# A change to a kernel

A Trainium2 kernel in raw Bass. Each change is traced through the code before it is run; then its result is given, and at the end why.

## The inputs

From the reference program:

~~~python
D_MODEL = 1024
BATCH = 1
SEQ = 512
DEPTH = 2
MIX_WIDTH = D_MODEL
MLA_WIDTH = D_MODEL // 2
SGU_WIDTH = D_MODEL // 4
POOL_WIDTH = D_MODEL // 4
MLA_HEADS = 4
V_HEAD = MLA_WIDTH // MLA_HEADS
QK_NOPE = 64
QK_ROPE = 32
QK_HEAD = QK_NOPE + QK_ROPE
Q_LORA = D_MODEL // 4
KV_LORA = D_MODEL // 8
ROPE_THETA = 10000.0
Q_BLOCK = 128
SGU_HEADS = 4
SGU_HEAD_DIM = SGU_WIDTH // SGU_HEADS
CHUNK = 128
POOL_WINDOWS = (2, 4, 8, 16)
POOL_GROUPS = len(POOL_WINDOWS)
POOL_GROUP_DIM = POOL_WIDTH // POOL_GROUPS
IN_WIDTH = Q_LORA + KV_LORA + QK_ROPE + 2 * SGU_WIDTH + POOL_WIDTH
FFN_HIDDEN = -(-8 * D_MODEL // (3 * 256)) * 256
EPS = 1e-6
HG_HEADS = 4
HG_HEAD_DIM = 128
HG_DIM = HG_HEADS * HG_HEAD_DIM
GLA_HEADS = 4
GLA_DK = 64
GLA_DV = 128
GLA_KDIM = GLA_HEADS * GLA_DK
GLA_VDIM = GLA_HEADS * GLA_DV
GLA_RANK = 16
GLA_TAU = 16.0
LA_CHUNK = 64
NSA_HEADS = 8
NSA_KV_GROUPS = 2
NSA_REP = NSA_HEADS // NSA_KV_GROUPS
NSA_DH = 64
NSA_DIM = NSA_HEADS * NSA_DH
SLC_BLK = 64
def setup_inputs(seed=0):
    out = dict(first_inputs(seed))
    for name, value in second_inputs(seed + 1).items():
        if name != "x":
            out[name + "_2"] = value
    return out
def setup_inputs(seed=0):
    import zlib
    import numpy as np
    out = dict(_drawn_inputs(seed))
    spreads = {}
    factors = {'g_mix_norm': 3.57,
     'g_q_lat': 8.0,
     'g_kv_lat': 4.229,
     'g_q_head': 7.56,
     'g_k_head': 8.0,
     'g_sgu_v': 26.944,
     'b_spatial': 8.0,
     'g_out_mla': 6.026,
     'g_out_sgu': 8.0,
     'g_out_pool': 8.0,
     'g_ffn_norm': 6.457,
     'norm1_g_2': 4.216,
     'hg_lb_2': 8.0,
     'hg_norm_g_2': 44.994,
     'gla_b_2': 4.319,
     'gla_norm_g_2': 43.733,
     'cmp_pos_k_2': 157.688,
     'cmp_pos_v_2': 123.098,
     'cmp_w1_k_2': 10.016,
     'cmp_w2_k_2': 9.751,
     'norm2_g_2': 19.251,
     'final_norm_g_2': 25.788,
     'cmp_w1_v_2': 2.724}
    for name, (base, spread) in spreads.items():
        noise = np.random.default_rng([zlib.crc32(name.encode()), seed]).standard_normal(out[name].shape)
        drawn = base * np.exp(spread * noise) if base else spread * noise
        out[name] = __import__('jax').numpy.asarray(drawn.astype(out[name].dtype))
    for name, factor in factors.items():
        out[name] = (out[name] * factor).astype(out[name].dtype)
    return out
~~~

## The kernel

This version passes the check below. Parts that the changes do not touch are left out, as marked.

~~~python
import math
from contextlib import ExitStack
import numpy as np
import concourse.bass as bass
from concourse import mybir
F32 = mybir.dt.float32
F32R = mybir.dt.float32r
I32 = mybir.dt.int32
U32 = mybir.dt.uint32
ACT = mybir.ActivationFunctionType
ALU = mybir.AluOpType
AX_X = mybir.AxisListType.X
P = 128
T = 512
# ... lines 15 to 33 left out
def columns(spec):
    out, at = {}, 0
    for name, n in spec:
        out[name] = slice(at, at + n)
        at += n
    return out, at
CONST, NCONST = columns([
# ... lines 41 to 53 left out
    def __init__(self, sem, per, start=0):
        self.sem, self.per, self.start = sem, per, start
    def __call__(self, n, k):
        return self.sem, n * self.per + (self.start + k)
def build(nc, xT, pos, wstream, params, const, outT):
    ctx = ExitStack()
    with ctx:
# ... lines 61 to 90 left out
        bank = [ctx.enter_context(nc.psum_tensor(f"bank{i}", [P, T], F32)) for i in range(8)]
# ... lines 92 to 117 left out
        TURN0 = [(PT0[g[0]], sum(NT - st for st in g) * P) for g in TURNS]
        sq = view(W0 + 5120, 2, T)
        m1 = {name: view(at, *dims) for name, at, dims in [
# ... lines 121 to 129 left out
        m2 = {}
        at = 0
        for name, dims in [("hq", (4, T)), ("hk", (4, T)), ("hlf", (4, T)), ("hv", (NT, T)), ("hy", (4, T)),
                           ("gq", (2, T)), ("gk", (2, T)), ("glf", (2, T)), ("gv", (NT, T)), ("gy", (4, T)),
                           ("nv", (NT, 256)), ("gate", (NT, 24)), ("hid", (126,)), ("kc", (62,)), ("vc", (128,)),
                           ]:
            m2[name] = view(at, *dims)
            at += int(np.prod(dims))
        assert at <= W0, at
        m2["nq"] = view(0, 4, T)
# ... lines 140 to 145 left out
        nprobT = [view(W0 + 5120, 1280), view(6144, 1280)]
# ... lines 147 to 166 left out
        branch_raw = [m2[name][:, c, :] for name in ("hy", "gy", "nq") for c in range(4)]
# ... lines 168 to 189 left out
        EARLY = 6
        OWN = ZS + EARLY - BY_SCALAR
        MERGE = [("gate", n) for n in range(EARLY, 12)] + [("branch", n) for n in range(6)] + \
# ... lines 193 to 305 left out
        ns_t = later(at_t, 48)
        ns_o = later(at_o, 32)
        ns_od = later(lat_n, 16)
# ... lines 309 to 351 left out
        mg_c = later(mx_sd, EARLY + 1)
# ... lines 353 to 362 left out
        no_y = signal("nsa_out_copied", 4)
# ... lines 364 to 379 left out
        def raw_block(i):
            return m2["nq"][:, i - 1, :] if 1 <= i < 5 else {0: m2["ck"][:, 0, :], 5: m2["ks"][:, 0, :], 6: raw_kw}[i]
        def lin_value(head, s):
            v = m2["hv"] if head < 4 else m2["gv"]
            return v[:, s, (head % 4) * P:(head % 4 + 1) * P]
        def lin_gate(head):
            return (m2["hy"] if head < 4 else m2["gy"])[:, head % 4, :]
        def pair(w):
            return w // 2, w % 2
        def steps_of(w):
            return [step for step in range(NT * w + 2 if w else 0, NT * w + 6) if step < 8 * NT]
        def pair_bank(step, e):
            return bank[2 + 2 * (step % 2) + e]
        def halves(a, m, which):
            return a.rearrange("p (g two m) -> p g two m", two=2, m=m)[:, :, which, :]
        def ends(a, m, which):
            v = a.rearrange("p (g two m) -> p g two m", two=2, m=m)[:, :, which, m - 1:m]
            return v.broadcast_to([P, T // (2 * m), m])
        def compact(a, m):
            return a.rearrange("p (g m) -> p g m", m=m)
        def diagonal(s):
            flat = ST[s].rearrange("p a b -> p (a b)")
            return [flat[:, 640 * i:640 * i + P] for i in range(NT)]
        def diag4(s):
            off = W0 + 2048 * s
            return arena[:, off:off + 2560].rearrange("p (a b) -> p a b", b=640)[:, :, 0:P]
        Y = {}
        order = [("hi", 4, 0), ("gv", 4, 4), ("nv", 2, 8), ("low", 1, 10), ("hf", 4, 11),
                 ("gdec", 2, None), ("hq", 4, 15), ("hog", 4, 19), ("gog", 4, 23), ("gk", 2, 27), ("gq", 2, 29),
                 ("nq", 4, 31), ("nkc", 1, 35), ("nks", 1, 36), ("nkw", 1, 37), ("nvc", 1, 38)]
        for name, n, tile in order:
            for i in range(n):
                Y[name, i] = (len(Y), tile)
        YKEYS = list(Y)
        YN = 41
        FILLERS = YKEYS[BEFORE:]
        FILL = {}
        for u in range(6):
            levels = (0, 1, 3, 4, 5, 6, 7, 8) if u < 4 else (1, 2, 3, 4, 5, 6, 7, 8)
            FILL |= {(u, v): (FILLERS[2 * u + n // 4], n % 4) for n, v in enumerate(levels)}
        def tile_of(key):
            return Y[key][1] + key[1]
        def split_done(l, s):
            if BY_SCALAR <= s < ZS + EARLY:
                return w2_l(l, 2 * (s - BY_SCALAR) + 2)
            return w2_split(l, s + 1 if s < ZS else s + 1 - OWN)
        def stream_tile(s):
            return s if s < ZS else GATE_TILE[s - ZS]
# ... lines 428 to 434 stand in the diff
            if i < 2:
                return mg_mm(l, EARLY - 1 + i)
            kind, n = MERGE[i - 2]
            return mg_mm(l, n + 1) if kind == "gate" else br_mm(l, 2 * n + 2)
        def cmp_bank(hd):
            return bank[(2, 0)[hd % 2]]
        def y_bank(g):
            return bank[(g + 1) % 3 if g < BEFORE else g % 2]
        def pv_bank(head):
            return bank[(7, 2)[head % 2]]
        def tile_in(l, base, per, t):
            return slot[t % RING], l * (16 * per // RING) + 16 * ((base + t) // RING + 1)
        FREE1 = [(w1_split, k + 1) for k in range(6)] + [(z_mm, 9), (z_mm, 16)] + \
                [(w1_split, 7 + k) for k in range(4 + ND)] + ["pad"]
        FREE2 = [(w2_split, k + 1) for k in range(BY_SCALAR)] + [(w2_l, 2 * k + 2) for k in range(ZS - BY_SCALAR)]
        for t in range(39, 49):
            FREE2.append((ch_mm, HIDDEN_TILE.index(t) + 1) if t in HIDDEN_TILE else
                         (w2_l, 2 * (ZS - BY_SCALAR + GATE_TILE.index(t)) + 2))
        FREE2 += [(w2_split, BY_SCALAR + i + 1) for i in range(NMERGE + ND)]
        assert len(FREE1) == MIX1_TILES and len(FREE2) == MIX2_TILES, (len(FREE1), len(FREE2))
        @block.sync
        def _(sp):
            def load(t, r):
                sp.dma_start(ring[:, r, :],
                             wstream[bass.ds(t, 1)].rearrange("a p n -> p (a n)")).then_inc(slot[r], 16)
            def params_in(n):
                sp.dma_start(par[:, :], params[bass.ds(n, 1)].rearrange("a p n -> p (a n)")).then_inc(s_par.sem, 16)
            def layer(l, nf, base, per, free):
                mix = len(free)
                def wait_product(t):
                    if t < 0:
                        sp.wait_ge(*w_split(nf, t + 1))
                    elif t < mix:
                        if free[t] == "pad":
                            sp.wait_ge(*tile_in(l, base, per, t))
                        else:
                            sem, k = free[t]
                            sp.wait_ge(*sem(l, k))
                    else:
                        sp.wait_ge(*w_split(nf, t - mix + 1))
                for t in range(RING, mix + 2 * RING):
                    wait_product(t - RING)
                    load(l * per + (base + t), t % RING)
                sp.wait_ge(*f_ready(nf, ND))
# ... lines 479 to 483 left out
            def next_layer(nf, at):
                for t in range(RING):
                    sp.wait_ge(*w_split(nf, t - RING + 1))
                    load(at + t, t)
# ... lines 488 to 512 left out
        def _(pe):
            def product(out, lhsT, rhs, start=True, stop=True):
                return pe.matmul(out, lhsT, rhs, start=start, stop=stop)
            ALL = slice(0, P)
            def token_sums(b, parts):
                for m in range(NT):
                    for i, (a, rows) in enumerate(parts):
                        last = product(b[:, m:m + 1], a[rows, m * P:m * P + P], C("ones", rows)[:, 0:1],
# ... lines 521 to 532 left out
            def spread_heads(b, r, first, n):
                rows = P // n
                for m in range(NT):
                    for e in range(n):
                        col = 4 * m + first + e
                        last = product(b[rows * e:rows * e + rows, m * P:m * P + P],
                                       r[:, col:col + 1].broadcast_to([P, rows]), C("ident"))
                return last
            def block_product(out, pair_, k, hi, lo, start, stop):
                ks = slice(k * P, k * P + P)
                product(out, pair_[0][:, ks], hi, start, False)
                product(out, pair_[0][:, ks], lo, False, False)
                return product(out, pair_[1][:, ks], hi, False, stop)
            def token_tile(pair_, blocks, cols, outs, coming=None):
                for n, k in enumerate(blocks):
# ... lines 548 to 551 left out
                    for m in range(NT):
                        ts = slice(m * P, m * P + P)
                        product(outs[m], u_hi[k][:, ts], pair_[0][:, ws], k == 0 and m % per_bank == 0, False)
                        product(outs[m], u_hi[k][:, ts], pair_[1][:, ws], False, False)
                        last = product(outs[m], u_lo[k][:, ts], pair_[0][:, ws], False,
                                       k == ND - 1 and m % per_bank == per_bank - 1)
                return last
            def halves_product(out, w, k, hi, lo, start, stop):
                ks = slice(k * P, k * P + P)
                product(out, w_hi[:, w, ks], hi, start, False)
                product(out, w_hi[:, w, ks], lo, False, False)
                return product(out, w_lo[:, w, ks], hi, False, stop)
# ... lines 564 to 632 left out
            def mixer1(l):
# ... lines 634 to 636 left out
                def dense(g, s, blocks=range(ND)):
                    if 0 in blocks:
                        pe.wait_ge(*w1_split(l, s + 1 if g else 0))
                        z_wait(g)
                    for k in blocks:
# ... lines 642 to 646 left out
                    if ND - 1 in blocks:
# ... lines 648 to 654 left out
                def lat_sum(i):
                    blocks = ((0, 1), (2,))[i]
                    pe.wait_ge(*z_sq(l, blocks[-1] + 1))
                    token_sums(bank[3 + i], [(m1["sqlat"][:, c, :], ALL) for c in blocks]).then_inc(lat_ss.sem, 1)
# ... lines 659 to 661 left out
                def head_sum(i):
                    pe.wait_ge(*hd_sq(l, (3, 5)[i]))
                    parts = ((0, 0), (1, 1), (2, 2)) if i == 0 else ((3, 0), (4, 1))
                    for m in range(NT):
                        for n, (c, ind) in enumerate(parts):
                            last = product(bank[6][:, 4 * m:4 * m + 4], m1["hsq"][:, c, m * P:m * P + P],
                                           C("ind")[:, 4 * ind:4 * ind + 4], n == 0, n == len(parts) - 1)
                    last.then_inc(hd_ss.sem, 1)
                def rotate(i):
                    pe.wait_ge(*hd_n(l, 3 * i + 3))
                    product(bank[(5, 3)[i]][:, :], C("rot1"), (qx, kx)[i][:, 2, :]).then_inc(hd_rot.sem, 1)
# ... lines 673 to 689 left out
                for i in range(3):
                    z_wait(6 + i)
                    for c in range(2):
                        at = c * 384 + i * P
                        last = product(bank[(6 + i) % 3][:, :], ring[:, 6 % RING, at:at + P], m1["qlat"][:, c, :],
# ... lines 695 to 698 left out
                for i in range(2):
                    z_wait(9 + i)
                    product(bank[(9 + i) % 3][:, :], ring[:, 7 % RING, i * P:i * P + P], m1["kvlat"])\
                        .then_inc(z_mm.sem, 1)
                def value(m):
                    g = (11, 12, 14, 15)[m]
                    z_wait(g)
                    product(bank[g % 3][:, :], m1["kvlat"][:, m * P:m * P + P],
# ... lines 707 to 729 left out
                def score_pair(w):
                    for t in range(NT):
# ... lines 732 to 736 left out
                        for e in range(2):
                            rows = slice(64 * e, 64 * e + 64)
                            product(outs[e], qx[rows, w, t * P:t * P + P], kx[rows, w, 0:n], True, False)
                        for e in range(2):
                            rows = slice(32 * (2 * w + e), 32 * (2 * w + e) + 32)
                            last = product(outs[e], qx[rows, 2, t * P:t * P + P], kx[rows, 2, 0:n], False, True)
                        last.then_inc(at_s.sem, 1)
                def turn_pair(w, g):
                    if g == 0:
                        pe.wait_ge(*at_c(l, w + 1))
                    for e in range(2):
# ... lines 748 to 750 left out
                        for st in TURNS[g]:
                            at = PT0[st] - TURN0[g][0]
                            for t in range(st, NT):
                                off = PS0[t] + st * P
                                last = pe.transpose(bank[e][:, at + (t - st) * P:at + (t - st + 1) * P],
                                                    nprob[w][e][:, off:off + P], C("ident"))
                        last.then_inc(at_t.sem, 1)
                def pooled(b):
# ... lines 759 to 761 left out
                    product(pool_bank(b)[:, :], par[:, PAR1["w_pool"]][:, b * P:b * P + P],
                            m1["win_m"][:, b, :]).then_inc(pl_mm.sem, 1)
                def pv_pair(w):
# ... lines 765 to 767 left out
                    for st in (0, 1, 3, 2):
                        if w and st == 3:
                            pooled(1)
                        pe.wait_ge(*at_o(l, 6 * w + 2 * (0, 1, 2, 1)[st] + 2))
                        for e in range(2):
                            c = (2 * w + e) * P
                            last = product(bank[2 + e][:, st * P:T], m1["V"][:, st, c:c + P],
                                           aprobT[e][:, PT0[st]:PT0[st] + (NT - st) * P], st == 0, st == 2)
# ... lines 776 to 785 left out
                def gated(b):
                    for hh in range(2):
                        hd = 2 * b + hh
                        for m in range(NT):
                            last = product(bank[4 + b][64 * hh:64 * hh + 64, m * P:m * P + P],
# ... lines 791 to 820 left out
                def out_part(j, part, b):
                    blocks = ((4, 5, 6, 7), (0, 1, 2, 3))[part]
                    for k in blocks:
                        last = block_product(b[:, :], weights1(10 + j), k, mix_hi[k], mix_lo[k],
                                             k == blocks[0], k == blocks[-1])
# ... lines 826 to 847 left out
            def mixer2(l):
                def project(key, part=None):
# ... lines 850 to 854 left out
                    if name == "gdec":
                        pe.wait_ge(*y_out(l, Y["low", 0][0] + 1))
                        last = product(b[:, :], par[0:16, PAR2["w_gla"]][:, i * P:i * P + P], ropec[0:16, :])
                    elif name in ("hi", "gv"):
# ... lines 859 to 864 left out
                    elif name == "nv":
# ... lines 866 to 871 left out
                    else:
# ... lines 873 to 878 left out
                        for k in range(ND) if part is None else (2 * part, 2 * part + 1):
# ... lines 880 to 882 left out
                            product(out, hi_[:, ks], h_hi[:, k, :], k == 0, False)
                            product(out, hi_[:, ks], h_lo[:, k, :], False, False)
                            last = product(out, lo_[:, ks], h_hi[:, k, :], False, k == ND - 1)
                    if part in (None, 3):
                        last.then_inc(y_mm.sem, 1)
                for key in YKEYS[:BEFORE]:
# ... lines 889 to 891 left out
                    elif key == ("hi", 2):
                        norm_spread(2 * l + 4)
                    elif key == ("hf", 0):
                        pe.wait_ge(*y_out(l, Y["low", 0][0] + 1))
                        for m in range(NT):
                            last = product(bank[3][:, m * 24:(m + 1) * 24], ropes[32:56, m * P:m * P + P],
# ... lines 898 to 900 left out
                for u, q, k, lf, heads in LIN:
                    for v in range(10):
# ... lines 903 to 920 left out
                        elif v == 8:
# ... lines 922 to 926 left out
                        for n, (to, ks_, qs) in enumerate(parts):
                            for g, (head, lo, hi) in enumerate(heads):
                                i = product(bank[3 + (group + g) % 4][:, to], kv[lo:hi, ks_], qv[lo:hi, qs])
# ... lines 930 to 946 left out
                def rotation(i):
# ... lines 948 to 951 left out
                    product(rotation_bank(i)[:, :], C("rot2"), raw_block(i)).then_inc(rp_mm.sem, 1)
                def hidden(n):
# ... lines 954 to 956 left out
                    elif n == 2:
# ... lines 958 to 961 left out
                    for p in range(8 * (n % 2), 8 * (n % 2) + 8):
                        at = p % 8 * 2 * (T // 16) + p // 8
                        last = product(b[:, 0:3 * NCMP], ring[:, t % RING, (p % 8) * P:(p % 8) * P + P],
                                       data[:, :, at:at + NCMP], p == 0, p == 15)
                    last.then_inc(ch_mm.sem, 1)
                def early_gate(r, blocks=range(ND)):
                    if 0 in blocks:
                        pe.wait_ge(*split_done(l, ZS + r))
                        if r >= 2:
                            pe.wait_ge(*mg_c(l, r - 1))
                        elif r == 1:
                            pe.wait_ge(*lo_o(l, 7))
                    for k in blocks:
                        last = halves_product(bank[6 + r % 2][:, :], r % 2, k, h_hi[:, k, :], h_lo[:, k, :],
                                              k == 0, k == ND - 1)
                    if ND - 1 in blocks:
# ... lines 978 to 993 left out
                for i in range(4):
                    for g in range(2):
                        last = product(bank[5][32 * i:32 * i + 32, g * 64:g * 64 + 64], m2["hid"][:, 62 + g * 31:94 + g * 31],
# ... lines 997 to 1004 left out
                product(bank[4][:, 0:62], par[:, PAR2["w2_k"]], m2["hid"][:, 0:62]).then_inc(cc_mm.sem, 1)
                early_gate(2, range(4, ND))
                def cmp_scores(p):
                    if p:
                        pe.wait_ge(*cs_m(l, 2 * p))
                    for t in range(NT):
                        for e in range(2):
                            rows, g = slice(64 * e, 64 * e + 64), p // 2
                            last = product(cmp_bank(e)[:, t * NCMP:(t + 1) * NCMP],
                                           m2["nq"][rows, p, t * P:t * P + P],
                                           m2["kc"][rows, g * NCMP:(g + 1) * NCMP])
                            if t == NT - 1:
                                last.then_inc(cs_mm.sem, 1)
                def cmp_turn(p):
                    pe.wait_ge(*cs_p(l, p + 1))
                    for hd in (2 * p, 2 * p + 1):
                        if hd >= 2:
                            pe.wait_ge(*cs_o(l, hd - 1))
                        for t in range(NT):
                            last = pe.transpose(bank[4 + hd % 2][0:NCMP, t * P:t * P + P],
                                                cm[p % 2][:, hd % 2, t * NCMP:(t + 1) * NCMP], C("ident"))
                        last.then_inc(cs_t.sem, 1)
                pe.wait_ge(*cc_o(l, 2))
                pe.wait_ge(*rp_o(l, 8))
                cmp_scores(0)
                cmp_scores(1)
                early_gate(3)
                early_gate(4, range(4))
                cmp_turn(0)
                cmp_scores(2)
                cmp_turn(1)
                cmp_scores(3)
                early_gate(4, range(4, ND))
                early_gate(5)
                cmp_turn(2)
                cmp_turn(3)
                pe.wait_ge(*mg_c(l, EARLY))
                pe.wait_ge(*rp_o(l, 16))
                def pair_scores(steps):
                    for step in steps:
                        w, t = step // NT, step % NT
                        j, win = pair(w)
                        keys = (m2["ks"], m2["kw"])[win]
                        if step >= 2:
                            pe.wait_ge(*ns_m(l, step - 1))
                        for e in range(2):
                            rows = slice(64 * e, 64 * e + 64)
                            last = product(pair_bank(step, e)[:, 0:(t + 1) * P], m2["nq"][rows, j, t * P:t * P + P],
                                           keys[rows, j // 2, 0:(t + 1) * P])
                        last.then_inc(ns_s.sem, 1)
                def pair_turn(w, g):
                    if not 0 <= w < 8:
                        return
# ... lines 1058 to 1094 stand in the diff
                        last.then_inc(ns_v.sem, 1)
                def lin_spread(hd):
                    if hd >= 4:
                        pe.wait_ge(*lo_n(l, hd - 3))
                    spread(bank[2 + hd % 4], four(lo_rstd, hd)).then_inc(lo_rs.sem, 1)
                def merge_gate(i, n, blocks=range(ND)):
# ... lines 1101 to 1110 stand in the diff
                                              k == 0, k == ND - 1)
                    if ND - 1 in blocks:
                        last.then_inc(mg_mm.sem, 1)
                def merge_branches(i, n):
                    pe.wait_ge(*w2_split(l, BY_SCALAR + i + 1))
                    for r in (2 * n, 2 * n + 1):
                        if r < 3:
                            pe.wait_ge(*lo_n(l, 8))
                            pe.wait_ge(*yb_r(l, 4 * r + 4))
                        else:
                            pe.wait_ge(*br_m(l, r - 2))
                        for c in range(4):
                            y = 4 * (r % 3) + c
                            last = halves_product(branch_bank(r)[:, :], i % 2, 4 * (r % 2) + c, branch_hi[y],
                                                  branch_lo[y], c == 0, c == 3)
                        last.then_inc(br_mm.sem, 1)
                pe.wait_ge(*cs_o(l, 8))
                pair_scores(steps_of(0))
                merge_gate(0, EARLY, range(4))
                for w in range(1, 9):
                    steps = steps_of(w)
                    pair_scores(steps[0:2])
                    pair_turn(w - 2, 1)
                    pair_turn(w - 2, 2)
                    if w == 1:
                        merge_gate(0, EARLY, range(4, ND))
                    if w == 8:
                        pe.wait_ge(*ns_m(l, 32))
                        pe.wait_ge(*lo_rc(l, 1))
                        for hd in range(4):
                            lin_spread(hd)
                    pair_pv(w - 2, (0, 1, 3, 2))
                    pair_scores(steps[2:4])
                    pair_turn(w - 1, 0)
                for g, part in enumerate(((0, 1, 2), (3, 4, 5), (6, 7))):
                    if g > 0:
                        pair_turn(7, g)
                    merge_gate(1, EARLY + 1, part)
                pair_pv(7, (0, 1, 3, 2))
                for hd in range(4, 8):
                    lin_spread(hd)
                for i, (kind, n) in enumerate(MERGE):
                    if kind == "branch":
                        merge_branches(i, n)
                    elif i > 1:
# ... lines 1156 to 1158 left out
            def lin_pv(l, head):
# ... lines 1160 to 1166 left out
                for st in range(NT):
                    last = product(pv_bank(head)[:, st * P:T], lin_value(head, st), ST[head % 2][:, st, st * P:T],
                                   st == 0, st == NT - 1)
# ... lines 1170 to 1183 left out
        def _(po):
# ... lines 1185 to 1192 left out
            def mixer1(l):
                for s in range(10 + ND):
# ... lines 1195 to 1198 left out
                    elif 4 <= s < 8:
                        po.wait_ge(*z_mm(l, s - 1))
                    elif s in (8, 9):
# ... lines 1202 to 1204 left out
                    elif s in (10, 11):
# ... lines 1206 to 1208 left out
                    elif s >= 12:
# ... lines 1210 to 1219 left out
            def mixer2(l):
                def split(s, it=0, clear=None):
# ... lines 1222 to 1227 left out
                    elif 4 <= s < 17:
                        po.wait_ge(*y_mm(l, s - 1))
                    elif s >= 17:
                        po.wait_ge(y_mm.sem, l * y_mm.per + it * 6 + (y_mm.start + s + 1))
                    halves(ring[:, s % RING, :], weights2(s), w2_h, l * w2_h.per + it * 6 + (w2_h.start + s + 1), w2_split)
                def split_merge(i):
# ... lines 1234 to 1237 left out
                    elif i == 2:
# ... lines 1239 to 1253 left out
            def ffn(l, nf, base, mix, per):
                def split(s, it=0):
# ... lines 1256 to 1260 left out
                    elif s < 2 * FB + 2:
# ... lines 1262 to 1296 left out
        def _(sc):
# ... lines 1298 to 1302 left out
            def front(n, nf, first=False):
                if not first:
                    sc.wait_ge(*s_par(nf, 16))
                for j in range(ND):
# ... lines 1307 to 1309 left out
                    elif j % 2 == 0:
# ... lines 1311 to 1314 left out
                    sc.activation(bank[j][:, :], x[:, j, :], ACT.Copy, scale=g)
                    sc.activation(u_hi[j], x[:, j, :], ACT.Copy, scale=g).then_inc(u_h.sem, 1)
# ... lines 1317 to 1321 left out
            def ffn(n, nf, gains, nsq):
                for j in range(ND):
                    sc.wait_ge(*x_ready(n, j + 1))
                    sc.activation(h_hi[:, j, :], x[:, j, :], ACT.Copy, scale=gains[:, j:j + 1]).then_inc(h_h.sem, 1)
# ... lines 1326 to 1329 left out
                sc.activation(rstd[:, 0, :], bank[6][:, :], ACT.Copy).then_inc(n_rp.sem, 1)
# ... lines 1331 to 1337 left out
            def mixer1(l):
# ... lines 1339 to 1341 left out
                def copy_z(g, dst, square=None, rows=ALL, done=None):
# ... lines 1343 to 1345 left out
                    sc.activation(dst, z_bank(g)[:, :], ACT.Copy).then_inc(z_out.sem, 1)
# ... lines 1347 to 1354 left out
                for b in range(2):
# ... lines 1356 to 1358 left out
                    sc.activation(m1["v"][:, 2 * b:2 * b + 2, :].rearrange("p a b -> p (a b)"), bank[1 + b][:, :],
                                  ACT.Copy).then_inc(z_out.sem, 1)
# ... lines 1361 to 1378 left out
                for m in range(NT):
                    sc.activation(m1["v"][:, m, :], m1["v"][:, m, :], ACT.Copy, scale=sg_rstd[:, m:m + 1])\
# ... lines 1381 to 1390 left out
                def copy_pair(w, g):
                    at, n = TURN0[g]
                    if w and g == 0:
                        sc.wait_ge(*at_v(l, 1))
                    for e in range(2):
                        sc.wait_ge(*at_t(l, 6 * w + 2 * g + e + 1))
                        sc.activation(aprobT[e][:, at:at + n], bank[e][:, 0:n], ACT.Copy).then_inc(at_o.sem, 1)
# ... lines 1398 to 1400 left out
                def out_high(c):
                    sc.activation(mix_hi[c], bank[2 + c % 2][:, :], ACT.Copy, scale=par[:, PAR1["g_out"]][:, c:c + 1])\
# ... lines 1403 to 1418 left out
                for b in range(2):
# ... lines 1420 to 1422 left out
                    sc.activation(mix[:, 6 + b, :], pool_bank(b)[:, :], ACT.Copy, scale=col).then_inc(pl_o.sem, 1)
# ... lines 1424 to 1436 left out
                for c in range(4, ND):
                    sc.wait_ge(*mx_n(l, c - 3))
                    sc.activation(mix_hi[c], mix[:, c, :], ACT.Copy).then_inc(wo_h.sem, 1)
# ... lines 1440 to 1442 left out
                sc.activation(rstd[:, 1, :], bank[5][:, :], ACT.Copy).then_inc(mx_c.sem, 1)
            def mixer2(l):
                def copy_out(key):
# ... lines 1446 to 1448 left out
                    if name in ("hi", "gv"):
                        sc.wait_ge(*y_mm(l, 4 if name == "hi" else 8))
                        src = bank[i + (0 if name == "hi" else 4)]
                        sc.activation(m2["hv" if name == "hi" else "gv"][:, i, :], src[:, :], ACT.Copy,
                                      scale=rstd4[:, i:i + 1]).then_inc(y_out.sem, 1)
                        return
                    if name == "nv":
                        sc.wait_ge(*y_mm(l, 10))
                        for m in (2 * i, 2 * i + 1):
                            last = sc.activation(m2["nv"][:, m, :], bank[i][:, (m % 2) * 256:(m % 2) * 256 + 256],
                                                 ACT.Copy, scale=rstd4[:, m:m + 1])
# ... lines 1460 to 1465 left out
                    elif name == "low":
                        sc.activation(ropes[32:56, :], b[32:56, :], ACT.Sigmoid)
                        last = sc.activation(ropec[0:16, :], b[0:16, :], ACT.Copy)
                    elif name == "gdec":
# ... lines 1470 to 1472 left out
                    elif name in ("hq", "hog", "gog"):
                        last = sc.activation(m2[{"hq": "hq", "hog": "hy", "gog": "gy"}[name]][:, i, :], b[:, :], ACT.Silu)
                    elif name in ("gq", "nq"):
                        last = sc.activation(m2[name][:, i, :], b[:, :], ACT.Copy, scale=0.125)
                    else:
# ... lines 1478 to 1481 left out
                        if name == "nvc":
                            last = sc.activation(by_residue(dst), by_token(b[:, :]), ACT.Copy)
                        else:
                            last = sc.activation(dst, b[:, :], ACT.Copy)
                    last.then_inc(y_out.sem, 1)
                def high(n, half):
# ... lines 1488 to 1493 left out
                    sc.activation(weights2(s)[0][:, c], ring[:, t % RING, c], ACT.Copy).then_inc(w2_a.sem, 1)
                def gate_copy(r):
                    sc.wait_ge(*mg_mm(l, r + 1))
                    sc.activation(m2["sig0"][:, r, :], bank[6 + r % 2][:, :], ACT.Copy).then_inc(mg_c.sem, 1)
                norm_std(2 * l + 4)
                for j in range(ND):
                    sc.wait_ge(*hn(l, j + 1))
                    sc.activation(h_hi[:, j, :], low_part[:, j, :], ACT.Copy).then_inc(hh_t.sem, 1)
# ... lines 1502 to 1504 left out
                sc.activation(m2["gate"].rearrange("p m n -> p (m n)"), bank[3][:, 0:NT * 24], ACT.Copy)
# ... lines 1506 to 1535 left out
                def out_sum(hd):
                    sc.wait_ge(*lo_ss(l, hd + 1))
                    sc.activation(four(lo_var, hd), pv_bank(hd)[:, 0:NT], ACT.Copy).then_inc(lo_o.sem, 1)
# ... lines 1539 to 1573 left out
                sc.activation(lo_std, lo_var, ACT.Sqrt, bias=eps(ALL), scale=1 / P).then_inc(lo_sd.sem, 1)
                def cmp_hidden(kv):
                    b = bank[5 - kv]
                    sc.wait_ge(*ch_mm(l, 2 * kv + 2))
                    sc.activation(small[:, 40 + kv:41 + kv], b[:, 2 * NCMP:2 * NCMP + 1], ACT.Copy).then_inc(ch_b.sem, 1)
                    sc.wait_ge(*ch_b(l, kv + 1))
                    sc.activation(m2["hid"][:, 62 * (1 - kv):62 * (1 - kv) + 62], b[:, 0:62], ACT.Gelu_apprx_tanh,
                                  bias=small[:, 40 + kv:41 + kv]).then_inc(ch_g.sem, 1)
                def cmp_exp(p):
                    sc.wait_ge(*cs_d(l, p + 1))
                    sc.activation(cm[p % 2], cm[p % 2], ACT.Exp).then_inc(cs_e.sem, 1)
                def cmp_copy(hd):
                    sc.wait_ge(*cs_t(l, hd + 1))
                    rows = slice(32 * (hd % 4), 32 * (hd % 4) + NCMP)
                    sc.activation(m2["cmpT"][rows, hd // 4, :], bank[4 + hd % 2][0:NCMP, :], ACT.Copy).then_inc(cs_o.sem, 1)
                gate_copy(0)
                cmp_hidden(0)
                high(12, 0)
                high(12, 1)
                gate_copy(1)
                sc.wait_ge(*cc_mm(l, 1))
                sc.activation(m2["vc"], bank[5][:, 0:P], ACT.Copy).then_inc(cc_o.sem, 1)
                cmp_hidden(1)
                high(13, 0)
                high(13, 1)
                sc.wait_ge(*cc_mm(l, 2))
                sc.activation(m2["kc"], bank[4][:, 0:62], ACT.Copy).then_inc(cc_o.sem, 1)
                gate_copy(2)
                cmp_exp(0)
                cmp_exp(1)
                high(14, 0)
                high(14, 1)
                gate_copy(3)
                for hd in range(2):
                    cmp_copy(hd)
                high(15, 0)
                high(15, 1)
                for hd in range(2, 4):
                    cmp_copy(hd)
                cmp_exp(2)
                gate_copy(4)
                cmp_exp(3)
                gate_copy(5)
                for hd in range(4, 8):
# ... lines 1618 to 1624 stand in the diff
                            sc.wait_ge(*ns_m(l, NT * w + t + 1))
                            for e in range(2):
                                c = 8 * (w % 2) + 4 * e + t
                                p_ = nprob[w % 3][e][:, PS0[t]:PS0[t] + (t + 1) * P]
                                last = sc.activation(p_, p_, ACT.Exp, bias=small[:, c:c + 1], scale=-1.0,
                                                     accum_out=small[:, 16 + c:17 + c])
                            last.then_inc(ns_e.sem, 1)
                    if w == 1:
                        sc.wait_ge(*mg_mm(l, EARLY + 1))
                        sc.activation(gate_raw, gate_bank(EARLY)[:, :], ACT.Copy).then_inc(mg_c.sem, 1)
                    if 1 <= w < 9:
                        if w >= 2:
                            sc.wait_ge(*ns_v(l, w - 1))
                        if w >= 3 and w % 2 == 1:
                            pair_out((w - 3) // 2)
                        for g in range(2):
                            at, n = TURN0[g]
                            for e in range(2):
                                sc.wait_ge(*ns_t(l, 6 * (w - 1) + 2 * g + e + 1))
                                sc.activation(nprobT[e][:, at:at + n], bank[6 + e][:, 0:n], ACT.Copy)\
                                    .then_inc(ns_o.sem, 1)
                pair_out(3)
                for n in range(EARLY + 1):
                    sc.wait_ge(*mg_c(l, n + 1))
                    raw, out = (m2["sig0"][:, n, :],) * 2 if n < EARLY else (gate_raw, m2["sig"][:, 0, :])
                    sc.activation(out, raw, ACT.Sigmoid).then_inc(mg_s.sem, 1)
                sc.wait_ge(*mg_s(l, EARLY + 1))
                for c in range(12):
                    sc.wait_ge(*(lo_n(l, c + 1) if c < 8 else no_y(l, c - 7)))
                    sc.activation(branch_hi[c], branch_raw[c], ACT.Copy).then_inc(yb_h.sem, 1)
                def gate_out(n):
                    sc.wait_ge(*mg_mm(l, n + 1))
                    if n >= 2 * EARLY:
                        sc.wait_ge(*br_m(l, n - 5))
                    sc.activation(m2["sig"][:, n % 6, :], gate_bank(n)[:, :], ACT.Sigmoid).then_inc(mg_s.sem, 1)
                def merged_high(j):
                    sc.wait_ge(*br_a(l, 2 * j + 2))
                    sc.activation(m_hi[j], m2["m"][:, j, :], ACT.Copy).then_inc(wo_h.sem, 1)
                for n in range(EARLY + 1, 24):
                    gate_out(n)
                    if n == 17:
                        for j in range(4):
                            merged_high(j)
                    elif n == 20:
# ... lines 1669 to 1693 left out
        def _(ve):
# ... lines 1695 to 1726 left out
            def ffn(n, nf, last=False):
# ... lines 1728 to 1752 left out
                for j in range(ND):
# ... lines 1754 to 1757 left out
                    elif last and j > 1:
# ... lines 1759 to 1966 left out
            def mixer2(l):
# ... lines 1968 to 1999 left out
                def place(v, group0, heads):
                    for n, (hd, _, _) in enumerate(heads):
# ... lines 2002 to 2009 left out
                        at = CONST["ident"].start + v * P
                        if v == 0:
                            mask = cst[:, at:at + P].unsqueeze(1).broadcast_to([P, NT, P])
                            last = mul(diag4(hd % 2), b[:, :].rearrange("p (a b) -> p a b", a=NT), mask)
                        elif v < 8:
                            m = 1 << (v - 1)
                            n = P // (2 * m)
                            mask = cst[:, at:at + P].rearrange("p (g two m) -> p g two m", two=2, m=m)[:, :, 1, :]
# ... lines 2018 to 2022 left out
                        elif v == 8:
# ... lines 2024 to 2100 left out
                def rope(i):
# ... lines 2102 to 2111 left out
                    if 1 <= i < 5:
                        add(m2["nq"][:, i - 1, :], ropec, ropes).then_inc(rp_o.sem, 1)
# ... lines 2114 to 2141 left out
                    mul(cm_rec, cm_rec, C("validcmp").unsqueeze(1).broadcast_to([P, 2, NT])).then_inc(cs_n.sem, 1)
                    ve.wait_ge(*cs_n(l, 4 * p + 3))
                    mul(cm_rec, cm_rec, gates[:, 2 * p:2 * p + 2, :, 0]).then_inc(cs_n.sem, 1)
                    ve.wait_ge(*cs_n(l, 4 * p + 4))
                    mul(c, c, per_tile(cm_rec)).then_inc(cs_p.sem, 1)
                rope(0)
                lows(11)
                for i in range(1, 5):
                    rope(i)
                ve.wait_ge(*lo_sd(l, 1))
                ve.reciprocal(lo_rstd, lo_std).then_inc(lo_rc.sem, 1)
                ve.memset(mask[:, 0:3 * P], 0.0).then_inc(ns_z.sem, 1)
                ve.tensor_copy(mask[:, 3 * P:4 * P], C("negdiag")).then_inc(ns_z.sem, 1)
                lows(12)
                rope(5)
                lows(13)
                cmp_shift(0)
                cmp_shift(1)
                cmp_norm(0)
                lows(14)
                cmp_norm(1)
                rope(6)
                cmp_shift(2)
                lows(15)
                cmp_shift(3)
                cmp_norm(2)
                cmp_norm(3)
                def pair_scale(w):
                    j, win = pair(w)
                    ve.wait_ge(*ns_e(l, NT * (w + 1)))
                    c = 8 * (w % 2)
                    inv = small[:, 32 + c:40 + c]
                    ve.reciprocal(inv, small[:, 16 + c:24 + c]).then_inc(ns_w.sem, 1)
                    ve.wait_ge(*ns_w(l, 2 * w + 1))
                    inv2 = inv.rearrange("p (e m) -> p e m", e=2)
                    mul(inv2, inv2, gates[:, 2 * j:2 * j + 2, :, 1 + win]).then_inc(ns_w.sem, 1)
                    ve.wait_ge(*ns_w(l, 2 * w + 2))
                    for e in range(2):
                        for t in range(NT):
                            v = nprob[w % 3][e][:, PS0[t]:PS0[t] + (t + 1) * P]
                            last = ve.tensor_scalar(v, v, small[:, 32 + c + 4 * e + t:33 + c + 4 * e + t], None, ALU.mult)
                    last.then_inc(ns_c.sem, 1)
                def last_turned(w):
                    at, n = TURN0[2]
                    if w:
# ... lines 2187 to 2193 stand in the diff
                        pair_scale(w - 1)
                    for step in steps_of(w):
                        ws, t = step // NT, step % NT
                        ve.wait_ge(*ns_s(l, step + 1))
                        if ws >= 3 and t == 0:
                            ve.wait_ge(*ns_t(l, 6 * (ws - 2)))
                        ve.memset(small[:, 60 + t:61 + t], 0.0)
                        for e in range(2):
                            c = 8 * (ws % 2) + 4 * e + t
                            n = (t + 1) * P
                            last = ve.tensor_tensor_reduce(
                                nprob[ws % 3][e][:, PS0[t]:PS0[t] + n], pair_bank(step, e)[:, 0:n],
                                mask[:, 4 * P - n:4 * P], op0=ALU.add, op1=ALU.min, scale=-1.0, scalar=3e38,
                                accum_out=small[:, c:c + 1])
                        last.then_inc(ns_m.sem, 1)
                        if w >= 2 and step == NT * w + 3:
                            last_turned(w - 2)
                    if w == 8:
                        last_turned(6)
                last_turned(7)
                for hd in range(8):
                    ve.wait_ge(*lo_rs(l, hd + 1))
                    y = lin_gate(hd)
                    mul(y, y, bank[2 + hd % 4][:, :]).then_inc(lo_n.sem, 1)
                for c in range(12):
                    ve.wait_ge(*yb_h(l, c + 1))
                    ve.tensor_tensor(branch_lo[c], branch_raw[c], branch_hi[c].bitcast(F32), ALU.subtract)\
                        .then_inc(yb_r.sem, 1)
                def merged_low(j):
                    ve.wait_ge(*wo_h(l + LAYERS, j + 1))
                    ve.tensor_tensor(m_lo[j], m2["m"][:, j, :], m_hi[j].bitcast(F32), ALU.subtract)\
                        .then_inc(wo_r.sem, 1)
                for r in range(24):
                    j, b = r // 3, r % 3
                    sig = m2["sig0" if r < EARLY else "sig"][:, r % 6, :]
                    m = m2["m"][:, j, :]
                    out = (m, ropec, ropes)[b]
                    ve.wait_ge(*mg_s(l, r + 1))
                    ve.wait_ge(*br_mm(l, r + 1))
                    mul(out, sig, branch_bank(r)[:, :]).then_inc(br_m.sem, 1)
                    if b > 0:
                        ve.wait_ge(*br_m(l, r + 1))
                        if b == 2:
                            ve.wait_ge(*br_a(l, 2 * j + 1))
# ... lines 2238 to 2243 left out
                    elif r == 21:
# ... lines 2245 to 2317 left out
def constants(hg_lb):
# ... lines 2319 to 2325 left out
    for m in range(P):
        if m % 64 < 8:
            rot[m + 8, m] = -1
        elif m % 64 < 16:
# ... lines 2330 to 2332 left out
    for m in range(P):
        at = m % 32
        rot[m - at + (at + 16) % 32, m] = -1 if at < 16 else 1
# ... lines 2336 to 2396 left out
def stream2(w_in, w1_k, w1_v, branches, w_out, gate, up, down):
    sizes = dict(hq=512, hf=512, hi=512, hog=512, gq=256, gk=256, gv=512, glr=16, gog=512, nq=512, nkc=128,
                 nvc=128, nks=128, nvs=128, nkw=128, nvw=128, ngate=24, mgate=3072)
    s, at = {}, 0
    for name, n in sizes.items():
        s[name] = w_in[:, at:at + n]
        at += n
# ... lines 2404 to 2407 left out
    out += [column_tiles(s[n]) for n in ("hf", "hq", "hog", "gog", "gk", "gq", "nq", "nkc", "nks", "nkw", "nvc")]
# ... lines 2409 to 2475 left out
~~~

## The check

Each version is built for the chip and then run in the instruction-level simulator with its race detector on. The run must end, and the outputs must be finite and agree with the reference within bounds. A version can fail by a data race, a semaphore race, a deadlock, NaN or inf, wrong values, a read of memory that it has not written, or a refusal by the build. The simulator fills memory that was never written with NaN and refuses most reads of bytes that still belong to an earlier tile.

## Change 1, to the kernel above

~~~diff
--- before.py
+++ after.py
@@ -428,7 +428,11 @@
         def rotation_bank(i):
             return bank[(0, 1, 3, 2, 0, 1, 3)[i]]
         def gate_bank(n):
-            return bank[1] if n == EARLY else bank[(0, 6, 7)[(n - EARLY - 1) % 3]]
+            return bank[1] if n < EARLY + 2 else bank[(6, 7, 0)[(n - EARLY - 2) % 3]]
+        def turn_bank(w, g, e):
+            if g == 2 and w < 7:
+                return bank[1][:, e * 2 * P:(e + 1) * 2 * P]
+            return bank[6 + e]
         def branch_bank(r):
             return bank[3 + r % 3]
         def merge_freed(l, i):
@@ -1058,37 +1062,38 @@
                     if g == 0:
                         pe.wait_ge(*ns_c(l, w + 1))
                     for e in range(2):
-                        if g > 0:
+                        if g == 2 and w == 0:
+                            pe.wait_ge(*mg_c(l, EARLY + 1))
+                        elif g == 2 and w < 7:
+                            pe.wait_ge(*ns_od(l, 2 * w))
+                        elif g > 0:
                             pe.wait_ge(*ns_o(l, 4 * w + 2 * g + e - 1))
                         elif w > 0:
-                            pe.wait_ge(*ns_od(l, 2 * w - 1 + e))
+                            pe.wait_ge(*ns_o(l, 4 * w - 1 + e))
                         for st in TURNS[g]:
                             at = PT0[st] - TURN0[g][0]
                             for t in range(st, NT):
                                 off = PS0[t] + st * P
-                                last = pe.transpose(bank[6 + e][:, at + (t - st) * P:at + (t - st + 1) * P],
+                                last = pe.transpose(turn_bank(w, g, e)[:, at + (t - st) * P:at + (t - st + 1) * P],
                                                     nprob[w % 3][e][:, off:off + P], C("ident"))
                         last.then_inc(ns_t.sem, 1)
                 def pair_pv(w, blocks):
                     if not 0 <= w < 8:
                         return
                     j, win = pair(w)
-                    if win == 0 and 0 in blocks:
-                        if j == 1:
-                            pe.wait_ge(*mg_c(l, EARLY + 1))
-                        elif j >= 2:
-                            pe.wait_ge(*no_y(l, j - 1))
+                    if win == 0 and 0 in blocks and j > 0:
+                        pe.wait_ge(*no_y(l, j))
                     at = 128 * win + 64 * (j // 2)
                     for st in blocks:
                         pe.wait_ge(*(ns_od(l, 2 * w + 2) if st == 2 else ns_o(l, 4 * w + 2 * (st > 0) + 2)))
                         for e in range(2):
-                            last = product(bank[j % 2][64 * e:64 * e + 64, st * P:T], m2["nv"][:, st, at:at + 64],
+                            last = product(bank[0][64 * e:64 * e + 64, st * P:T], m2["nv"][:, st, at:at + 64],
                                            nprobT[e][:, PT0[st]:PT0[st] + (NT - st) * P], win == 0 and st == 0, False)
                     if win and 2 in blocks:
                         for e in range(2):
                             hd = 2 * j + e
                             rows = slice(32 * (hd % 4), 32 * (hd % 4) + NCMP)
-                            last = product(bank[j % 2][64 * e:64 * e + 64, :],
+                            last = product(bank[0][64 * e:64 * e + 64, :],
                                            m2["vc"][rows, (j // 2) * 64:(j // 2) * 64 + 64],
                                            m2["cmpT"][rows, hd // 4, :], False, True)
                     if 2 in blocks:
@@ -1101,10 +1106,12 @@
                     if 0 in blocks:
                         pe.wait_ge(*w2_split(l, BY_SCALAR + i + 1))
                         if n == EARLY + 1:
-                            pe.wait_ge(*no_y(l, 3))
+                            pe.wait_ge(*ns_od(l, 14))
                         elif EARLY + 1 < n < EARLY + 4:
                             pe.wait_ge(*ns_od(l, 16))
-                        elif n >= EARLY + 4:
+                        elif n == EARLY + 4:
+                            pe.wait_ge(*no_y(l, 4))
+                        elif n > EARLY + 4:
                             pe.wait_ge(*mg_s(l, n - 2))
                     for k in blocks:
                         last = halves_product(gate_bank(n)[:, :], i % 2, k, h_hi[:, k, :], h_lo[:, k, :],
@@ -1618,7 +1625,7 @@
                     cmp_copy(hd)
                 def pair_out(j):
                     sc.wait_ge(*ns_v(l, 2 * j + 2))
-                    sc.activation(m2["nq"][:, j, :], bank[j % 2][:, :], ACT.Copy).then_inc(no_y.sem, 1)
+                    sc.activation(m2["nq"][:, j, :], bank[0][:, :], ACT.Copy).then_inc(no_y.sem, 1)
                 for w in range(10):
                     if w < 8:
                         for t in range(NT):
@@ -2187,7 +2194,7 @@
                         ve.wait_ge(*ns_v(l, w))
                     for e in range(2):
                         ve.wait_ge(*ns_t(l, 6 * w + 5 + e))
-                        ve.tensor_copy(nprobT[e][:, at:at + n], bank[6 + e][:, 0:n]).then_inc(ns_od.sem, 1)
+                        ve.tensor_copy(nprobT[e][:, at:at + n], turn_bank(w, 2, e)[:, 0:n]).then_inc(ns_od.sem, 1)
                 ve.wait_ge(*ns_z(l, 2))
                 for w in range(9):
                     if w >= 1:
~~~

### Trace

1. Hunks in order.
- `gate_bank`: gates 6 and 7 go to bank 1; gates 8, 9, 10, ... cycle through banks 6, 7, 0. New `turn_bank(w, g, e)`: for g = 2, w < 7, `bank[1][:, e*256:(e+1)*256]`, otherwise `bank[6 + e]`.
- `pair_turn`: new waits on `mg_c`, `ns_od`, `ns_o`; the transposes write `turn_bank`.
- `pair_pv`: output always bank 0; wait `no_y(l, j)` for j > 0; the `mg_c` wait moves out.
- `merge_gate`: n = 7 waits `ns_od(l, 14)`, n = 10 waits `no_y(l, 4)`, n > 10 waits `mg_s(l, n - 2)`.
- `pair_out` on ScalarE reads bank 0.
- `last_turned` on VectorE reads `turn_bank(w, 2, e)`.

2. Counts. `ns_t` gains 6 per w (48 in all), value 6w + 2g + e + 1 after turn (w, g, e). `ns_o` gains 4 per w (32), value 4w + 2g + e + 1. `ns_od` gains 2 per w (16), value 2w + e + 1. All three match `later(at_t, 48)`, `later(at_o, 32)`, `later(lat_n, 16)`.

3. Shape of the g = 2 half. `TURNS` is left out. `pair_pv` waits `ns_od` only for `st == 2`, and `ns_o(4w + 4)` for st = 1 and 3, so g = 2 holds st = 2: (4 − 2)·128 = 256 columns. Each half of bank 1 is 256 fp32 columns, so the transposes at columns 0:128 and 128:256 and the copy `[:, 0:n]` fit exactly.

4. Are the two halves of bank 1 kept apart between engines within one w? TensorE, `pair_turn(w, 2)`:
- e = 0: wait, two transposes into bank 1 columns 0:256, `then_inc(ns_t)` to 6w + 5.
- e = 1: wait `ns_od(l, 2 * w)` (or `mg_c(l, 7)` for w = 0), the same value as for e = 0 and already met; two transposes into columns 256:512; `ns_t` to 6w + 6.

VectorE, `last_turned(w)`, e = 0: `ve.wait_ge(*ns_t(l, 6 * w + 5 + e))` is 6w + 5, then it reads bank 1 columns 0:256.
- w = 0: the read waits for `ns_t` ≥ 5, and `ns_v` not at all. The e = 1 transposes complete at 6.
- w = 3: the read waits for `ns_v` ≥ 3 (`pair_pv(2)`, earlier on TensorE) and `ns_t` ≥ 23; the e = 1 writes complete at 24.
- w = 6: 41 against 42.

Another order for the pair? `last_turned(0)` follows step 11 in VectorE's w = 2 trip. `steps_of(2)` is 10..13. TensorE issues `pair_scores(10, 11)`, then `pair_turn(0, 1)`, then `pair_turn(0, 2)`. VectorE's last wait before the read, `ns_s(l, 12)`, comes from step 11, which precedes these turns. In the other direction, the e = 1 transposes wait for no `ns_od` value of this w (that would be 2w + 1). So nothing orders the VectorE read of columns 0:256 against the TensorE write of columns 256:512. Both span 128 partitions of bank 1. The Trainium skill, "PSUM — Partial Sum Buffer", states that two engines on one bank × quadrant collide even at disjoint columns, and that guards must go by bank, not by address. Before the change e = 0 and e = 1 used banks 6 and 7. This is an unordered bank conflict for each w from 0 to 6, first at w = 0.

5. Reuse of bank 1 across trips. Turn (0, 2) waits `mg_c(l, 7)`, the `gate_raw` copy of gate 6 on ScalarE in its w = 1 trip, which waits `mg_mm(l, 7)`, finished on TensorE in trip w = 1. Turn (1, 2) waits `ns_od` ≥ 2, both reads of w = 0; turn (6, 2) waits 12. Gate 7 waits `ns_od(l, 14)`, both reads of w = 6. Ordered, and no cycle: `last_turned(6)` runs at VectorE's w = 8 after turn (6, 2).

6. Banks 6 and 7. For w < 7 their last reader is ScalarE's g = 1 copy. Turn (w, 0, e) waits `ns_o` ≥ 4w − 1 + e; the g = 1 copy of w − 1 gives 4(w − 1) + 3 + e, the same number (w = 1: 3, 4). Turn (w, 1, e) waits 4w + 1 + e, the g = 0 copy. Turn (7, 2, e) falls to `elif g > 0`: 31 + e, the g = 1 copies of w = 7. The ScalarE copies for w − 1 depend on turn (w − 1, 1), which TensorE issues before turn (w, 0). Each write is covered.

7. Bank 0 for `pair_pv`. j = 1: `pair_pv(2)` waits `no_y` ≥ 1, from `pair_out(0)` in ScalarE's w = 3 trip. That trip needs `ns_m` 13..16 (steps 12..15) and `ns_v` ≥ 2. TensorE runs `pair_pv(2)` in its w = 4 trip after `pair_scores(18, 19)`, and `pair_pv(1)` and steps up to 17 in trip 3, so all inputs exist. It also waits `ns_o` ≥ 10, issued after `pair_out(0)` on the same ScalarE trip. j = 2 and 3 use trips 5 and 7 likewise. `pair_out(j)` waits `ns_v(2j + 2)`, the end of the group. The group opens with `start` true at win = 0, st = 0 per 64-partition half; no other matmul enters bank 0 meanwhile, and the transposes into bank 1 clear only bank 1's bits. Sound.

8. Merge gates. n = 8, 9 write banks 6, 7 after `ns_od` ≥ 16, the reads by `last_turned(7)`. n = 10 writes bank 0 after `no_y` ≥ 4, `pair_out(3)`. n = 11 writes bank 6 after `mg_s` ≥ 9, the sigmoid of gate 8; n = 13 writes bank 0 after `mg_s` ≥ 11, gate 10's. n = 23: (23 − 8) % 3 = 0, bank 6, after `mg_s` ≥ 21, gate 20, also bank 6. Gate 7 is read by `gate_out(7)` after `mg_mm` ≥ 8; later writers of bank 1 after the merge are in left-out lines.

9. Early gates use `bank[6 + r % 2]` directly, so `gate_bank` returning bank 1 for n < 6 touches nothing printed.

10. Weighing. The counts in steps 5 to 8 close and give no deadlock. The one fault is step 4: VectorE reads half of bank 1 while TensorE may write the other half, with no semaphore between them on any schedule, first in `last_turned(0)` of the first `mixer2`. The bytes are disjoint, so a check that tracked only bytes would pass; a bank conflict is the expected first failure.

Verdict before the run: it fails with a data race (chance of passing: 15 in 100).

### Result

The version failed with a data race.

~~~text
PsumBankConflict: PSUM bank conflict (core 0): DVE READ(bank1) and the earlier PE WRITE(bank1) both use PSUM bank 1, partitions 0-31, and nothing orders them: the earlier instruction is PE instruction #6338 and engine DVE is only synchronized with PE instructions through #6336.
Prior Instruction I-5389 :  PE Matmult out=[dt.float32@bank1_set+384:[[512, 128], [1, 128]]] in=[dt.float32@cst_set:[[2873, 128], [1, 128]], dt.float32@arena_set+21152:[[34304, 128], [1, 128]]] start_tensor_calc=True stop_tensor_calc=True is_transpose=True tile_size=(128, 128) tile_position=(0, 0)  update:S[attention_block_turned]++1
Current Instruction I-13286 : DVE TensorCopy wait:S[attention_block_turned]>=29 out=[dt.float32@arena_set+24992:[[34304, 128], [1, 256]]] in=[dt.float32@bank1_set:[[512, 128], [1, 256]]]  update:S[latent_normed]++1
~~~

## Trying a fix

Step 4 found this fault. `last_turned`, e = 0, waits only on `attention_block_turned` (`ns_t`), here 29, and is ordered through PE #6336. #6338 writes bank 1 from column 384. The repair must count both half-bank increments before either read; TensorE needs no new wait.

~~~diff
--- before.py
+++ after.py
@@ -2194,5 +2194,5 @@
                         ve.wait_ge(*ns_v(l, w))
                     for e in range(2):
-                        ve.wait_ge(*ns_t(l, 6 * w + 5 + e))
+                        ve.wait_ge(*ns_t(l, 6 * w + (6 if w < 7 else 5 + e)))
                         ve.tensor_copy(nprobT[e][:, at:at + n], turn_bank(w, 2, e)[:, 0:n]).then_inc(ns_od.sem, 1)
                 ve.wait_ge(*ns_z(l, 2))
~~~

For w < 7 both copies now follow the last transpose into bank 1, and the next `pair_turn(w + 1, 2)` already waits for both copies. The e = 1 transposes wait for no copy of their own w, so no cycle arises and no count changes. For w = 7 banks 6 and 7 remain separate. The remaining risk is a second conflict hidden by this one, such as a later writer of bank 1 on left-out lines; that risk looks small. Chance of passing: 88 in 100.

The patched version passed the check.

The pass confirms that this one wait was the fault the check met; the patched version was not run on a chip. The patch cures it and keeps the move to bank 1. It gives up the overlap of the e = 0 copy with the e = 1 transposes, which one bank forbids. For w < 7, a `ns_od(l, 2 * w + 1)` wait before the e = 1 transposes was another place, not tried, so "must count both half-bank increments before either read" is too strong. For w = 6, "the next `pair_turn(w + 1, 2)` already waits for both copies" is false: that turn uses banks 6 and 7, and gate 7 waits `ns_od(l, 14)`.

## Why change 1 failed

The rule comes from the Trainium skill, "PSUM — Partial Sum Buffer": two engines on one bank × quadrant collide even at disjoint columns. Before the change `bank[6 + e]` gave each e its own bank, so a wait for its own transposes was enough.

A chip would be harmed when the two accesses overlap in time: by the same page, status 1004 and, in most cases, wrong data in part of the read (not run).

The trace in hindsight. The trace's forecast was right, and step 4 decided it. That the reported pair falls in `last_turned(0)` is likely but rests on the left-out start of `later`.

Step 3 inferred 256 columns with `TURNS` left out; the message confirms the width with its read of `[1, 256]`. Step 8 left later writers of bank 1 to unprinted lines; the patched version changes one wait only, so the check found nothing there or in steps 5 to 7. The doubt in step 10 is settled: the checker goes by bank, not by bytes alone.

To carry over. When a change packs two matmul or transpose outputs into column halves of one PSUM bank, check that another engine's read of one half is ordered against every TensorE write to the other half on the same quadrants: either the read waits for the write, or the write waits for the read.
